# A change to a kernel

A Trainium2 kernel in Tile for eight cores. Each change is traced through the code before it is run; then its result is given, and at the end why.

## The inputs

From the reference program:

~~~python
D_MODEL = 1024
BATCH = 1
SEQ = 256
DEPTH = 1
HEAD_DIM = 64
N_MIX_HEADS = D_MODEL // HEAD_DIM
GLA_HEADS = N_MIX_HEADS // 4
MOBA_HEADS = N_MIX_HEADS // 2
RWKV_HEADS = N_MIX_HEADS - GLA_HEADS - MOBA_HEADS
GLA_W = GLA_HEADS * HEAD_DIM
MOBA_W = MOBA_HEADS * HEAD_DIM
RWKV_W = RWKV_HEADS * HEAD_DIM
D_MIX = GLA_W + MOBA_W + RWKV_W
GLA_LOWRANK = 16
GLA_TAU = 16.0
GLA_CHUNK = 64
MOBA_BLOCK = 256
MOBA_TOPK = 3
Q_CHUNK = 128
RWKV_LORA = 32
RWKV_GN_EPS = 64e-5
N_BUCKETS = 32
MAX_DISTANCE = 4096
LN_EPS = 1e-5
DN_ALPHA = (2.0 * DEPTH) ** 0.25
DN_BETA = (8.0 * DEPTH) ** -0.25
GLA_COLS = 4 * GLA_W + GLA_LOWRANK
MOBA_COLS = 4 * MOBA_W
RWKV_COLS = 4 * RWKV_W + 2 * RWKV_LORA
D_IN = GLA_COLS + MOBA_COLS + RWKV_COLS
kernel_name = "hymba_style_gla_moba_rwkv7_deepnorm"
_drawn_inputs = setup_float32
def setup_float32(seed: int = 0) -> dict:
    key = jax.random.key(0)
    ks = jax.random.split(key, 20)
    L = DEPTH
    f32 = jnp.float32
    nrm = lambda k_, shp: jax.random.normal(k_, shp, f32)
    col_scale = jnp.ones((D_IN,), f32)
    for start, width in ((2 * GLA_W, GLA_W), (GLA_COLS + 2 * MOBA_W, MOBA_W),
                         (GLA_COLS + MOBA_COLS + 2 * RWKV_W, RWKV_W)):
        col_scale = col_scale.at[start:start + width].set(DN_BETA)
    return {
        "x": nrm(ks[0], (BATCH, SEQ, D_MODEL)),
        "w_in": nrm(ks[1], (L, D_MODEL, D_IN)) * D_MODEL ** -0.5 * col_scale,
        "w_out": nrm(ks[2], (L, D_MIX, D_MODEL)) * D_MIX ** -0.5 * DN_BETA,
        "gla_a_up": nrm(ks[3], (L, GLA_LOWRANK, GLA_W)) * GLA_LOWRANK ** -0.5,
        "gla_a_bias": nrm(ks[4], (L, GLA_W)) * 0.5,
        "gla_norm_w": 1.0 + 0.05 * nrm(ks[5], (L, HEAD_DIM)),
        "moba_rel_bias": nrm(ks[6], (N_BUCKETS, MOBA_HEADS)) * 0.5,
        "rwkv_mu": jax.random.uniform(ks[7], (L, RWKV_COLS), f32),
        "rwkv_w_up": nrm(ks[8], (L, RWKV_LORA, RWKV_W)) * 0.1,
        "rwkv_w0": jax.random.uniform(ks[9], (L, RWKV_W), f32, -6.0, 1.0),
        "rwkv_a_up": nrm(ks[10], (L, RWKV_LORA, RWKV_W)) * 0.5 * RWKV_LORA ** -0.5,
        "rwkv_a0": nrm(ks[11], (L, RWKV_W)) * 0.5,
        "rwkv_k_k": 0.85 + 0.05 * nrm(ks[12], (L, RWKV_W)),
        "rwkv_k_a": 1.0 + 0.05 * nrm(ks[13], (L, RWKV_W)),
        "rwkv_r_k": nrm(ks[14], (L, RWKV_W)) * 0.1,
        "rwkv_gn_w": 1.0 + 0.05 * nrm(ks[15], (L, RWKV_W)),
        "rwkv_gn_b": 0.02 * nrm(ks[16], (L, RWKV_W)),
        "ln_w": 1.0 + 0.05 * nrm(ks[17], (L, D_MODEL)),
        "ln_b": 0.02 * nrm(ks[18], (L, D_MODEL)),
    }
def setup_float32(seed=0):
    import zlib
    import numpy as np
    out = dict(_drawn_inputs(seed))
    spreads = {}
    factors = {'gla_a_up': 3.992,
     'gla_norm_w': 6.822,
     'moba_rel_bias': 5.266,
     'rwkv_w_up': 8.0,
     'rwkv_k_k': 43.324,
     'rwkv_k_a': 7.393,
     'rwkv_r_k': 4.068,
     'rwkv_gn_w': 8.0,
     'rwkv_gn_b': 40.774,
     'ln_b': 2.909}
    for name, (base, spread) in spreads.items():
        noise = np.random.default_rng([zlib.crc32(name.encode()), seed]).standard_normal(out[name].shape)
        drawn = base * np.exp(spread * noise) if base else spread * noise
        out[name] = jnp.asarray(drawn.astype(out[name].dtype))
    for name, factor in factors.items():
        out[name] = (out[name] * factor).astype(out[name].dtype)
    return out
def setup_inputs():
    return {k: jnp.asarray(v).astype(jnp.bfloat16) for k, v in setup_float32(0).items()}
~~~

## The kernel

This version passes the check below. Parts that the changes do not touch are left out, as marked.

~~~python
import numpy as np
import ml_dtypes
from concourse import mybir
import concourse.bass as bass
from concourse.libnrt import PhysicalAddress, get_dma_mask_from_physical, logical_to_physical_core_id
BF = mybir.dt.bfloat16
F32 = mybir.dt.float32
A = mybir.AluOpType
AF = mybir.ActivationFunctionType
C0 = 0.5 * float(np.exp(-0.5))
ALPHA = float(2.0 ** 0.25)
LN_EPS = 1e-5
GN_EPS = 64e-5
GROUPS = [list(range(8))]
def input_shard_spec():
    h4 = ("core_b", "hbm")
    return {
        "gla_a_up": (None, None, h4),
        "gla_a_bias": (None, h4),
        "moba_rel_bias": (None, h4),
        "rwkv_w_up": (None, None, h4),
        "rwkv_w0": (None, h4),
# ... lines 23 to 29 left out
    }
def route(arm, other):
    base = arm.logical - arm.logical % 8
    to = PhysicalAddress.from_phys(logical_to_physical_core_id(base))
    mask = get_dma_mask_from_physical(arm.pa.phys, to.phys)
    peer = get_dma_mask_from_physical(logical_to_physical_core_id(base + other), to.phys)
    return dict(pid=to.pnc, routing_id=to.rid, dma_engine_mask=mask), bin(peer).count("1")
def _consts():
    i = np.arange(128)
    t, s = i[:, None], i[None, :]
    same16 = (t // 16) == (s // 16)
    hi = np.float32(ALPHA).astype(ml_dtypes.bfloat16).astype(np.float32)
    blocks = [
        t == s,
        s == t + 64,
        t <= s,
        (s == t) * hi,
        (s == t) * (ALPHA - hi),
# ... lines 48 to 54 left out
    one = np.concatenate([np.asarray(m, np.float32) for m in blocks], axis=1)
    two = np.zeros((128, 640), np.float32)
# ... lines 57 to 63 left out
def kernel(tc, ins, outs):
# ... lines 65 to 68 left out
    c1_d = nc.inline_tensor(c1, name="const_a")
    c2_d = nc.inline_tensor(c2, name="const_b")
    pid = nc.partition_id()
    wv = w_in[0].rearrange("(c p) e -> p c e", p=128)
    with (
        tc.sbuf_pool(name="sb", bufs=1) as sb,
        tc.psum_pool(name="ps", bufs=1) as ps,
        tc.tile_pool(name="dr", bufs=1, space=bass.MemoryType.DRAM) as dr,
    ):
        def bank(k, shape, dt=F32, name=None):
            return ps.tile(shape, dt, name=name or f"bank{k}", tag=f"bank{k}")
        cA = sb.tile([128, 1408], BF, name="cA")
        cB = sb.tile([128, 640], BF, name="cB")
        xp = sb.tile([128, 4, 2, 256], BF, name="xp")
        xT = sb.tile([128, 8, 258], BF, name="xT")
# ... lines 84 to 90 left out
        rows_b = sb.tile([5, 128], BF, name="rows_b")
# ... lines 92 to 96 left out
        nc.vector.memset(xT[:, :, 0:2], 0.0)
        def warm(n, k=0, w=512):
            wp = bank(k, [128, 512], name="wp")
            for _ in range(n):
                nc.tensor.matmul(wp[:, 0:w], lhsT=wz[:, 0:128], rhs=wz[:, 0:w], start=True, stop=True)
        def front(act):
            warm(3)
            for j in range(4):
                for dd in range(2):
                    pt = bank((6, 7, 4, 5)[2 * (j % 2) + dd], [128, 256], BF, name="pt")
                    for t in range(2):
                        nc.tensor.transpose(pt[:, 128 * t:128 * t + 128], xp[:, j, t, 128 * dd:128 * dd + 128], ident)
                    if dd and act:
                        nc.scalar.copy(xT[:, 2 * j + dd, 2:258], pt[:])
                    else:
                        nc.vector.tensor_copy(xT[:, 2 * j + dd, 2:258], pt[:])
        oM = sb.tile([128, 256], BF, name="oM")
        oL = sb.tile([128, 256], BF, name="oL")
        wz = sb.tile([128, 512], BF, name="wz")
        nc.vector.memset(wz[:], 0.0)
        every = sb.tile([128, 8, 256], BF, name="every")
        nc.vector.memset(every[:], 0.0)
        epsc = sb.tile([128, 2], F32, name="epsc")
        nc.vector.memset(epsc[:, 0:1], 0.0)
        nc.vector.memset(epsc[:, 1:2], 256.0 * LN_EPS)
        wm = sb.tile([128, 4, 1024], BF, name="wm")
        wl = sb.tile([128, 4, 1024], BF, name="wl")
        xr = sb.tile([128, 256], BF, name="xr")
        lnb = sb.tile([128, 2, 256], BF, name="lnb")
        gm = sb.tile([128, 128], F32, name="gm")
        def proj(o, w, c, lo, n):
            m = w.shape[2]
            for j in range(8):
                nc.tensor.matmul(o, lhsT=w[:, j, :], rhs=xT[:, j, lo:lo + n], start=(j == 0), stop=(j == 7),
                                 tile_position=(0, 64 * c) if m == 64 else None)
        def proj_chunks(o, w, shift):
            for j in range(8):
                for c in range(2):
                    lo, n = (128 * c + 1, 129) if shift else (128 * c + 2, 128)
                    nc.tensor.matmul(o[64 * c:64 * c + 64, 0:n], lhsT=w[:, j, :], rhs=xT[:, j, lo:lo + n],
                                     start=(j == 0), stop=(j == 7), tile_position=(0, 64 * c))
        def tail_loads():
            nc.sync.dma_start(out=wm[:], in_=w_out[0, 256:768].rearrange("(r p) n -> p r n", p=128))
            nc.sync.dma_start(out=wl[0:64], in_=w_out[0, 0:256].rearrange("(r p) n -> p r n", p=64))
            for j in range(4):
                nc.sync.dma_start(out=xr[32 * j:32 * j + 32, :], in_=x[0, bass.ds(pid * 32, 32), 256 * j:256 * j + 256])
            for i, nme in enumerate(("ln_w", "ln_b")):
                a = ins[nme][0]
                nc.sync.dma_start(out=lnb[:, i, :], in_=bass.AP(a.tensor, a.offset, [[256, 4], [0, 32], [1, 256]]))
            nc.sync.dma_start(out=wl[64:128], in_=w_out[0, 768:1024].rearrange("(r p) n -> p r n", p=64))
        with tc.If(pid < 4) as cond:
            gla_moba(nc, tc, sb, bank, dr, ins, pid, wv, cA, cB, c1_d, c2_d, front, proj, proj_chunks, xT, oM, oL, gm, tail_loads)
        with cond.Else():
            rwkv(nc, tc, sb, bank, ins, pid, wv, cA, cB, c1_d, c2_d, front, warm, proj_chunks, xT, oM, oL, gm, wm, rows_b, tail_loads)
        y = [bank(i, [128, 128], name=f"y{i}") for i in range(2)]
        rM = sb.tile([128, 8, 32], BF, name="rM")
        rL = sb.tile([128, 12, 32], BF, name="rL")
        with tc.collective(replica_groups=GROUPS, shared_outs=[rM[:], rL[:]], sems=3) as cc:
            sends = ((rM[:], oM[:]), (rL[0:64, 4:12, :], oL[0:64]), (rL[64:128, 0:8, :], oL[64:128]))
            for (dst, src), s in zip(sends, cc.sems):
                cc.remote_dma_broadcast_einops(dst, src, remote_sem=s, rearrange="R p (S t) -> S p R t")
            for (dst, src), s in zip(sends, cc.sems):
                cc.wait_inc(s, 16, acquire=[dst])
        for hf in range(2):
            for i in range(2):
                nc.tensor.matmul(y[hf][:], lhsT=cA[:, 384 + 128 * i:512 + 128 * i], rhs=xr[:, 128 * hf:128 * hf + 128],
                                 start=(i == 0), stop=False, skip_group_check=True)
        for hf in range(2):
            for r_, w_, base in ((rM, wm, 0), (rL, wl, 4)):
                for r in range(4):
                    for j in range(4):
# ... lines 168 to 170 left out
        with tc.manual_schedule(engines={mybir.EngineType.DVE, mybir.EngineType.Activation, mybir.EngineType.PE}):
            st = sb.tile([128, 2, 2], F32, name="st")
            junk = sb.tile([128, 2, 128], BF, name="junk")
            yw = sb.tile([128, 256], F32, name="yw")
            gst = bank(2, [128, 2], name="gst")
            nc.tensor.matmul(gst[:], lhsT=gm[:], rhs=epsc[:], start=True, stop=False)
            for hf in range(2):
# ... lines 178 to 180 left out
                nc.vector.tensor_tensor(yw[:, sl], y[hf][:], lnb[:, 0, sl], op=A.mult)
                nc.tensor.matmul(gst[:], lhsT=gm[:], rhs=st[:, hf], start=False, stop=(hf == 1))
            gs = sb.tile([128, 4], F32, name="gs")
            nc.vector.tensor_scalar(gs[:, 0:2], gst[:], -1.0, None, op0=A.mult)
            nc.vector.scalar_tensor_tensor(gs[:, 2:3], gs[:, 0:1], gs[:, 0:1], gs[:, 1:2], op0=A.mult, op1=A.add)
            nc.scalar.activation(gs[:, 2:3], gs[:, 2:3], AF.Abs_reciprocal_sqrt, scale=-1.0)
            zo = sb.tile([128, 256], BF, name="zo")
            nc.vector.scalar_tensor_tensor(yw[:], lnb[:, 0, :], gs[:, 0:1], yw[:], op0=A.mult, op1=A.add)
            nc.vector.scalar_tensor_tensor(zo[:], yw[:], gs[:, 2:3], lnb[:, 1, :], op0=A.mult, op1=A.add)
        with tc.collective(replica_groups=GROUPS, shared_outs=[every[:]], sems=2) as cc:
            for arm in tc.SwitchCoreId([mybir.EngineType.Pool], n=128):
                rank = arm.logical % 8
                send, _ = route(arm, 0)
                for i, s in enumerate(cc.sems):
                    p = slice(64 * i, 64 * i + 64)
                    cc.remote_dma(every[p, rank, :], zo[p], remote_sem=s, **send)
                if rank == 0:
                    total = sum(route(arm, r)[1] for r in range(8))
                    for i, s in enumerate(cc.sems):
                        cc.wait_inc(s, total, acquire=[every[64 * i:64 * i + 64]])
        for j in range(4):
            eng = nc.sync if j % 2 else nc.scalar
            eng.dma_start(out=out[0, :, 256 * j:256 * j + 256].rearrange("(r t) n -> t r n", r=8),
                          in_=every[32 * j:32 * j + 32])
def gla_moba(nc, tc, sb, bank, dr, ins, pid, wv, cA, cB, c1_d, c2_d, front, proj, proj_chunks, xT, oM, oL, gm, tail_loads):
    ident = cA[:, 0:128]
    half = lambda c: slice(64 * c, 64 * c + 64)
    wq = sb.tile([128, 8, 128], BF, name="wq")
    wk = sb.tile([128, 8, 128], BF, name="wk")
    wvv = sb.tile([128, 8, 128], BF, name="wvv")
    wg = sb.tile([128, 8, 128], BF, name="wg")
    lw = sb.tile([128, 8, 16], BF, name="lw")
    lin = [sb.tile([128, 8, 64], BF, name=f"lin{q}") for q in range(4)]
    T = sb.tile([128, 2, 256], BF, name="T")
    vd = dr.tile([2, 384], BF, name="vd")
    vda = vd[:]
    rb = sb.tile([32, 2], BF, name="rb")
    prow = sb.tile([1, 128], BF, name="prow")
    aup = sb.tile([128, 64], BF, name="aup")
    nwb = sb.tile([128, 2, 64], BF, name="nwb")
    one1 = sb.tile([1, 1], BF, name="one1")
    vr = sb.tile([2, 384], BF, name="vr")
    cs = sb.tile([128, 129], F32, name="cs")
    ba, ua, na = (ins[n][0] for n in ("gla_a_bias", "gla_a_up", "gla_norm_w"))
    with tc.manual_schedule():
        nc.scalar.preload_act_table_set("natural_log_exp_and_others")
        nc.gpsimd.dma_start(out=nwb[:], in_=bass.AP(na.tensor, na.offset, [[0, 128], [0, 2], [1, 64]]))
        nc.gpsimd.dma_start(out=cB[:, 512:640], in_=c2_d[:, 512:640])
        nc.gpsimd.dma_start(out=cB[:, 0:128], in_=c2_d[:, 0:128])
        nc.gpsimd.memset(oL[64:128], 0.0)
        ldl = lambda q: nc.sync.dma_start(out=lin[q][:], in_=wv[:, :, bass.ds(pid * 64 + 256 * q, 64)])
        ldm = lambda w, lo: nc.sync.dma_start(out=w[:], in_=wv[:, :, bass.ds(pid * 128 + lo, 128)])
        nc.sync.dma_start(out=lw[:], in_=wv[:, :, 1024:1040])
        nc.sync.dma_start(out=prow[:], in_=bass.AP(ba.tensor, ba.offset, [[64, 1], [0, 2], [1, 64]]))
        for c in range(2):
            nc.sync.dma_start(out=aup[64 * c:64 * c + 16, :], in_=ua)
        nc.sync.dma_start(out=rb[:], in_=ins["moba_rel_bias"][:, :])
        nc.sync.dma_start(out=cB[0:32, 256:512], in_=c2_d[0:32, 256:512])
        ldl(1)
        ldm(wq, 1040)
        ldl(0)
        ldm(wk, 1552)
        nc.vector.memset(vr[:, 256:384], -1.0e30)
        nc.vector.memset(one1[:], 1.0)
        epsb = sb.tile([128, 1], F32, name="epsb")
        nc.vector.memset(epsb[:], LN_EPS)
# ... lines 247 to 249 left out
        for j in range(8):
            for c in range(2):
                nc.tensor.matmul(plw[64 * c:64 * c + 16, :], lhsT=lw[:, j, :], rhs=xT[:, j, 128 * c + 2:128 * c + 130],
                                 start=(j == 0), stop=(j == 7), tile_position=(0, 64 * c))
        pab = bank(3, [128, 1], name="pab")
        nc.tensor.matmul(pab[:], lhsT=prow[:], rhs=one1[:], start=True, stop=True)
        vb = bank(0, [2, 256], name="vb")
        nc.tensor.matmul(vb[:], lhsT=rb[:], rhs=cB[0:32, 256:512], start=True, stop=True)
        adn = sb.tile([128, 128], BF, name="adn")
        nc.vector.tensor_copy(adn[0:16, :], plw[0:16, :])
        nc.scalar.copy(adn[64:80, :], plw[64:80, :])
        abias = sb.tile([128, 1], F32, name="abias")
        nc.vector.tensor_copy(abias[:], pab[:])
        nc.vector.tensor_copy(vr[:, 0:256], vb[:])
        nc.sync.dma_start(out=vd[:], in_=vr[:])
        ldl(2)
        nc.sync.dma_start(out=T[:], in_=bass.AP(vda.tensor, vda.offset, [[1, 128], [384, 2], [1, 256]]))
        nc.sync.dma_start(out=cA[:, 128:640], in_=c1_d[:, 128:640])
        ldl(3)
        ldm(wvv, 2064)
        ldm(wg, 2576)
        tail_loads()
        pz = bank(2, [128, 128], name="pz")
        for c in range(2):
# ... lines 274 to 277 left out
        az = sb.tile([128, 128], F32, name="az")
        mz = sb.tile([128, 128], F32, name="mz")
# ... lines 280 to 284 left out
        u = sb.tile([128, 128], F32, name="u")
        nc.vector.tensor_scalar(u[:], cs[:, 1:129], cs[:, 64:65], 1280.0, op0=A.subtract, op1=A.min)
        nc.vector.tensor_scalar(u[:], u[:], -1280.0, None, op0=A.max)
        e1 = sb.tile([128, 128], F32, name="ge1")
        e2 = sb.tile([128, 128], F32, name="ge2")
        em = sb.tile([128, 1], F32, name="gem")
        el = sb.tile([128, 1], BF, name="gel")
        nc.scalar.activation(e2[:], u[:], AF.Exp, scale=-1.0 / 16)
        nc.scalar.activation(e1[:], u[:], AF.Exp, scale=1.0 / 16)
        nc.scalar.activation(em[:], cs[:, 64:65], AF.Exp, scale=1.0 / 16)
        nc.gpsimd.tensor_copy(el[:], e1[:, 127:128])
        nc.gpsimd.tensor_copy(gm[:], cB[:, 0:128])
        pq = bank(5, [128, 256], name="pq")
        proj(pq[:], wq, 0, 2, 256)
        qs = sb.tile([128, 256], BF, name="qs")
        nc.scalar.mul(qs[:], pq[:], 0.125)
        pgq = bank(6, [128, 128], name="pgq")
        proj_chunks(pgq, lin[0], False)
        qt = sb.tile([128, 128], BF, name="qt")
        kh = sb.tile([128, 128], BF, name="gkh")
# ... lines 305 to 308 left out
        ks = sb.tile([128, 256], BF, name="ks")
# ... lines 310 to 312 left out
        khT = sb.tile([128, 64], BF, name="gkhT")
# ... lines 314 to 321 left out
        vT = sb.tile([128, 2, 64], BF, name="gvT")
        nc.scalar.copy(vT[:], pgv[:])
        nmx = sb.tile([128, 4], F32, name="nmx")
        sm = sb.tile([128, 4], F32, name="sm")
        P = sb.tile([128, 2, 384], BF, name="P")
        blocks = ((0, 128), (128, 384))
        sc = [bank(5 + h, [128, 384], name="sc") for h in range(2)]
        def scores(h):
            tp = (64 * h, 0)
            for b, (l, r) in enumerate(blocks):
                nc.tensor.matmul(sc[h][:, l:r], lhsT=qs[half(h), 128 * b:128 * b + 128], rhs=ks[half(h), 0:r - l], start=True, stop=False, tile_position=tp)
                nc.tensor.matmul(sc[h][:, l:r], lhsT=cB[:, 512:640], rhs=T[:, h, 128 - 128 * b:256], start=False, stop=True)
        def softmax(h):
            for b, (l, r) in enumerate(blocks):
                i = 2 * h + b
                nc.vector.tensor_reduce(nmx[:, i:i + 1], sc[h][:, l:r], axis=mybir.AxisListType.X, op=A.max, negate=True)
                nc.scalar.activation(P[:, h, l:r], sc[h][:, l:r], AF.Exp, bias=nmx[:, i:i + 1], accum_out=sm[:, i:i + 1])
        PTg = sb.tile([128, 2, 128], BF, name="PTg")
# ... lines 340 to 348 left out
        psh = bank(4, [128, 1], name="psh")
# ... lines 350 to 352 left out
        scl = sb.tile([128, 1], F32, name="gscl")
        nc.vector.tensor_tensor(scl[:], psh[:], em[:], op=A.mult)
        S1 = sb.tile([128, 64], BF, name="gS1")
# ... lines 356 to 368 left out
        ss = sb.tile([128, 2], F32, name="gss")
        junk = sb.tile([128, 128], F32, name="gjunk")
# ... lines 371 to 374 left out
        rs = sb.tile([128, 4], F32, name="rs")
        nc.vector.reciprocal(rs[:], sm[:])
        for h in range(2):
            for b, (l, r) in enumerate(blocks):
                nc.vector.tensor_scalar(P[:, h, l:r], P[:, h, l:r], rs[:, 2 * h + b:2 * h + b + 1], None, op0=A.mult)
        ptp = [bank((0, 5)[h], [128, 384], BF, name="ptp") for h in range(2)]
        for h in range(2):
            for b in range(3):
                nc.tensor.transpose(ptp[h][:, 128 * b:128 * b + 128], P[:, h, 128 * b:128 * b + 128], ident)
        sgg = gput()
        f1 = sb.tile([128, 128], F32, name="gf1")
        nc.gpsimd.tensor_tensor(f1[:], sgg[:], nwb[:].rearrange("p a b -> p (a b)"), op=A.mult)
        pg = bank(7, [128, 256], name="pg")
        proj(pg[:], wg, 0, 2, 256)
        vs = sb.tile([128, 2, 128], BF, name="vs")
        nc.scalar.copy(vs[:], pv[:])
        PT = sb.tile([128, 2, 384], BF, name="PT")
        nc.scalar.copy(PT[:, 0, :], ptp[0][:])
        nc.vector.tensor_copy(PT[:, 1, :], ptp[1][:])
        og = sb.tile([128, 128], BF, name="og")
        for c in range(2):
            nc.vector.scalar_tensor_tensor(og[:, half(c)], pY[c][:], ss[:, c:c + 1], f1[:, half(c)], op0=A.mult, op1=A.mult)
        mg, mt, mput = silu_parts(nc, sb, pg[:], [128, 256], "mg")
        mg()
        mt()
        po = bank(6, [128, 256], name="po")
        for h in range(2):
            tp = (0, 64 * h)
# ... lines 403 to 405 left out
        pto = bank(1, [64, 256], BF, name="gpto")
        for c in range(2):
            nc.tensor.transpose(pto[:, 128 * c:128 * c + 128], og[:, half(c)], ident)
        nc.vector.tensor_copy(oL[0:64], pto[:])
        sg = mput()
        nc.scalar.preload_act_table_set("abs_reciprocal_sqrt_and_small")
        nc.vector.tensor_tensor(oM[:], po[:], sg[:], op=A.mult)
def silu_parts(nc, sb, src, shape, tag, scale=1.0):
    t = sb.tile(shape, F32, name=f"sl_{tag}")
    o = sb.tile(shape, F32, name=f"so_{tag}")
    def clamp():
        nc.vector.tensor_scalar(t[:], src, -80.0, None, op0=A.max)
    def sigmoid():
        nc.scalar.activation(t[:], t[:], AF.Exp, scale=-1.0)
        nc.scalar.activation(t[:], t[:], AF.Ln, bias=1.0)
        nc.scalar.activation(t[:], t[:], AF.Exp, scale=-1.0)
    def put():
        nc.vector.scalar_tensor_tensor(o[:], t[:], scale, src, op0=A.mult, op1=A.mult)
        return o
    return clamp, sigmoid, put
def rwkv(nc, tc, sb, bank, ins, pid, wv, cA, cB, c1_d, c2_d, front, warm, proj_chunks, xT, oM, oL, gm, wm, rows_b, tail_loads):
    ident = cA[:, 0:128]
    W = {q: sb.tile([128, 8, 64], BF, name=f"w_{q}") for q in ("l", "r", "k", "v", "g")}
    base = {"r": 3088, "k": 3344, "v": 3600, "g": 3856}
    ld = lambda q: nc.sync.dma_start(out=W[q][:], in_=wv[:, :, bass.ds(pid * 64 + (base[q] - 256), 64)])
    rows_a = sb.tile([4, 128], BF, name="rows_a")
    rows_c = sb.tile([3, 128], BF, name="rows_c")
    wup = sb.tile([128, 64], BF, name="wup")
    muv = ins["rwkv_mu"][0, 0:1024].rearrange("(q x) -> q x", q=4)
    off = nc.s_assert_within(pid * 64 - 256, 0, 192)
    with tc.manual_schedule():
# ... lines 437 to 450 left out
        blk2 = sb.tile([128, 2], BF, name="blk2")
        cpm = sb.tile([128, 2], F32, name="cpm")
        cs = sb.tile([128, 129], F32, name="rcs")
        ones = sb.tile([128, 128], F32, name="ones")
# ... lines 455 to 461 left out
        gne = sb.tile([128, 1], F32, name="gne")
# ... lines 463 to 475 left out
        hB = sb.tile([128, 8], F32, name="hB")
        omk = sb.tile([128, 2], F32, name="omk")
        par = sb.tile([128, 5], F32, name="par")
        d1 = sb.tile([128, 5], F32, name="d1")
# ... lines 480 to 487 left out
        q = {}
        def proj_part(nme, pb, lo, hi):
            for j in range(lo, hi):
                for c in range(2):
                    nc.tensor.matmul(pb[64 * c:64 * c + 64, 0:129], lhsT=W[nme][:, j, :], rhs=xT[:, j, 128 * c + 1:128 * c + 130],
                                     start=(j == 0), stop=(j == 7), tile_position=(0, 64 * c))
        def shift_proj(nme, k):
            pb = bank(k, [128, 129], name=f"p_{nme}")
            proj_part(nme, pb, 0, 8)
            return pb
        def mix_a(nme, i, pb):
            m = sb.tile([128, 128], F32, name=f"m_{nme}")
            nc.scalar.activation(m[:], pb[:, 0:128], AF.Identity, scale=par[:, i:i + 1])
            return m
        def mix_b(nme, i, pb, m, dt):
            t = sb.tile([128, 128], dt, name=f"q_{nme}")
            nc.vector.scalar_tensor_tensor(t[:], pb[:, 1:129], d1[:, i:i + 1], m[:], op0=A.mult, op1=A.add)
            q[nme] = t
        f32t = lambda nme, n=128: sb.tile([128, n], F32, name=nme)
# ... lines 507 to 509 left out
        lt = sb.tile([128, 128], BF, name="lt")
# ... lines 511 to 528 left out
        sq = sb.tile([128, 128], BF, name="sq")
        nc.scalar.activation(sq[:], k[:], AF.Square, scale=hB[:, 2:3])
        nc.scalar.activation(ta[:], pda[1][:], AF.Tanh, scale=0.5, bias=hB[:, 1:2])
        pg = shift_proj("g", 5)
# ... lines 533 to 538 left out
        rnb = sb.tile([128, 2], BF, name="rnb")
# ... lines 540 to 548 left out
            nc.tensor.matmul(rnB[64 * c:64 * c + 64, :], lhsT=rnb[:, c:c + 1].to_broadcast([128, 64]), rhs=ident,
                             start=True, stop=True, tile_position=(0, 64 * c))
        proj_part("v", pv, 4, 8)
        kr = f32t("kr")
        nc.vector.scalar_tensor_tensor(kr[:], rnB[:], -0.5, kq[:], op0=A.mult, op1=A.mult)
        e1 = f32t("re1", 129)
        e2 = f32t("re2")
        em = f32t("rem", 1)
        el = sb.tile([128, 1], BF, name="rel")
        nc.scalar.activation(e1[:], cs[:], AF.Exp, scale=-C0, bias=bm[:, 0:1])
# ... lines 559 to 564 left out
        at = sb.tile([128, 128], BF, name="at")
        bh = sb.tile([128, 128], BF, name="bh")
        kh = sb.tile([128, 128], BF, name="kh")
        rt = sb.tile([128, 128], BF, name="rt")
# ... lines 569 to 581 left out
        mm = lambda o, l, r_, st=True, sp=True, tp=None: nc.tensor.matmul(o, lhsT=l, rhs=r_, start=st, stop=sp, tile_position=tp)
        def addmm(o, base_, l, r_):
            mm(o, ident, base_, True, False)
            mm(o, l, r_, False, True)
        half = lambda c: slice(64 * c, 64 * c + 64)
        pA = [bank(c, [128, 3, 128], name=f"pA{c}") for c in range(2)]
        dd = [sb.tile([128, 2, 128], BF, name=f"dd{c}") for c in range(2)]
        lo_ = [sb.tile([128, 128], BF, name=f"lo{c}") for c in range(2)]
        ak = [sb.tile([128, 128], BF, name=f"ak{c}") for c in range(2)]
# ... lines 591 to 603 left out
        D, DT = [dd[c][:, 0] for c in range(2)], [dd[c][:, 1] for c in range(2)]
        Q = [None, None]
        for c in range(2):
            t = sb.tile([128, 128], BF, name=f"q0{c}")
            nc.gpsimd.tensor_tensor(t[:], DT[c], ident, op=A.add)
            Q[c] = t[:]
        nc.vector.tensor_scalar(hB[:, 4:7], ppc[:], 0.5, None, op0=A.mult)
        pw = lambda c, n: bank(4 + c, [128, 2, 128], name=f"pw{n}_{c}")
        pq = lambda c, n: bank(c, [128, 128], name=f"pq{n}_{c}")
        sbt = lambda nme, c, n=128: sb.tile([128, n], BF, name=f"{nme}_{c}")
        both = range(2)
        def power(P, n, pair=True, tr=False):
            out = []
            for c in both:
                o = pw(c, n)
                p, pt = P[c]
                if pair or not tr:
                    mm(o[:, 0], pt, p)
                if pair or tr:
                    mm(o[:, 1 if pair else 0], p, pt)
                out.append(o)
            return out
        def take(ps_, n, pair=True):
            out = []
            for c in both:
                w = 256 if pair else 128
                t = sbt(f"P{n}", c, w)
                nc.scalar.copy(t[:], ps_[c][:].rearrange("p a b -> p (a b)")[:, 0:w])
                out.append((t[:, 0:128], t[:, 128:256]) if pair else (t[:], None))
            return out
        def apply(Q, L, n):
            out = []
            for c in both:
                w = Q[c].shape[1]
                o = pq(c, n)
                mm(o[:, 0:w], L[c], Q[c])
                out.append(o)
            return out
        def add(Q, ps_, n):
            out = []
            for c in both:
                w = Q[c].shape[1]
                t = sbt(f"Q{n}", c, w)
                nc.vector.tensor_tensor(t[:], ps_[c][:, 0:w], Q[c], op=A.add)
                out.append(t[:])
            return out
        P = [(D[c], DT[c]) for c in both]
        o = power(P, 1)
        proj_part("r", pr, 3, 8)
        P = take(o, 1)
        nc.scalar.activation(sgm[:], g[:], AF.Tanh, scale=0.5)
        for c in both:
            nc.vector.tensor_tensor(lo_[c][:], pA[c][:, 0], cA[:, 896:1024], op=A.mult)
        vT = sb.tile([128, 128], BF, name="vT")
        rr = [sb.tile([128, 64 + 64 * c], BF, name=f"rr{c}") for c in both]
        kb = sb.tile([128, 2, 64], BF, name="kb")
# ... lines 660 to 667 left out
        P = take(o, 2)
        mr_ = mix_a("r", 0, pr)
        Q = add(Q, oq, 2)
        mix_b("r", 0, pr, mr_, F32)
        r = q["r"]
        nc.gpsimd.tensor_tensor(rt[:], r[:], e1[:, 1:129], op=A.mult)
        rkr = sb.tile([128, 128], BF, name="rkr")
        nc.gpsimd.tensor_tensor(rkr[:], r[:], km[:], op=A.mult)
        nc.vector.tensor_copy(vT[:], pvc[:])
        pB = [bank(2 + c, [128, 2, 128], name=f"pB{c}") for c in both]
        o = power(P, 3, pair=False)
        oq = apply(Q, [P[c][0] for c in both], 3)
        pkv = bank(6, [128, 128], name="pkv")
        for c in both:
            mm(pkv[:, half(c)], ak[c][:], vT[:, half(c)])
        P = take(o, 3, pair=False)
        for c in both:
            nc.scalar.copy(rr[c][:, 0:64], pkv[:, half(c)])
        Q = add(Q, oq, 3)
        nc.vector.tensor_copy(rr[1][:, 64:128], ptr[:, 3])
        sg2 = sb.tile([128, 128], BF, name="sg2")
        nc.vector.scalar_tensor_tensor(sg2[:], sgm[:], 1.0, g[:], op0=A.add, op1=A.mult)
        oq = apply(Q, [P[c][0] for c in both], 4)
        for c in both:
            mm(pB[c][:, 0], bh[half(c)], rt[half(c)], tp=(64 * c, 0))
            mm(pB[c][:, 1], kh[half(c)], rt[half(c)], tp=(64 * c, 0))
        Q = add(Q, oq, 4)
        R = [rr[c][:] for c in both]
        bor = sb.tile([128, 128], BF, name="bor")
        nc.gpsimd.tensor_scalar(bor[:], cA[:, 1152:1280], hB[:, 4:5], None, op0=A.mult)
        sgw = sb.tile([128, 128], BF, name="sgw")
        nc.gpsimd.tensor_scalar(sgw[:], sg2[:], hB[:, 5:6], None, op0=A.mult)
        o = [pw(c, 5) for c in both]
        for c in both:
            mm(o[c][:, 0], Q[c], lo_[c][:])
            mm(o[c][:, 1], lo_[c][:], Q[c])
        oq = [pq(c, 5) for c in both]
        nR = (64, 128)
        for c in both:
            mm(oq[c][:, 0:nR[c]], Q[c], R[c])
        nc.scalar.copy(kb[:], ptr[:, 0:2])
        P = take(o, 5)
        R = [sbt("R5", c, nR[c])[:] for c in both]
        for c in both:
            nc.vector.tensor_copy(R[c], oq[c][:, 0:nR[c]])
        ab = [sb.tile([128, 2, 128], BF, name=f"ab{c}") for c in both]
        abm = cA[:, None, 256:384].to_broadcast([128, 2, 128])
        nc.vector.tensor_tensor(ab[0][:], pB[0][:], abm, op=A.mult)
        pf = bank(7, [128, 128], BF, name="pf")
        nc.tensor.transpose(pf[:], sgw[:], ident)
        o = power(P, 6)
        oq = apply(R, [P[c][1] for c in both], 6)
        pbo = bank(6, [128, 128], name="pbo")
        mm(pbo[:], bor[:], rkr[:])
        P = take(o, 6)
        f1 = sb.tile([128, 128], BF, name="rf1")
        nc.scalar.copy(f1[:], pf[:])
        R = add(R, oq, 6)
        nc.vector.tensor_tensor(ab[1][:], pB[1][:], abm, op=A.mult)
        o = power(P, 7, pair=False, tr=True)
        oq = apply(R, [P[c][1] for c in both], 7)
        psh = bank(7, [128, 1], name="rpsh")
        mm(psh[:], cA[:, 128:256], el[:])
        P = take(o, 7, pair=False)
        nc.scalar.preload_act_table_set("abs_reciprocal_sqrt_and_small")
        R = add(R, oq, 7)
        scl = sb.tile([128, 1], F32, name="rscl")
        nc.vector.tensor_tensor(scl[:], psh[:], em[:], op=A.mult)
        f2 = sb.tile([128, 128], F32, name="rf2")
        nc.vector.tensor_tensor(f2[:], pbo[:], v[:], op=A.mult)
        nc.gpsimd.tensor_copy(gm[:], cB[:, 0:128])
        pn = bank(2, [128, 64], name="rpn")
        mm(pn[64:128, :], kb[:, 0], vT[:, 0:64], True, False, (0, 64))
        pG = bank(3, [128, 128], name="rpG")
        mm(pG[64:128, :], ident[:, 64:128], rt[:], True, False, (0, 64))
        oq = apply(R, [P[c][0] for c in both], 8)
        X = add(R, oq, 8)
# ... lines 745 to 749 left out
        S1 = sb.tile([128, 64], BF, name="rS1")
        nc.vector.tensor_scalar(S1[64:128, :], pn[64:128, :], scl[64:128, :], None, op0=A.mult)
        G = sb.tile([128, 128], BF, name="rG_")
        nc.vector.tensor_copy(G[64:128, :], pG[64:128, :])
        mm(pY[1][:], ab[1][:, 1], vT[:, 64:128], True, False)
        mm(pY[1][:], ab[1][:, 0], X[1][:, 0:64], False, False)
        mm(pY[1][:], G[64:128, :], S1[64:128, :], False, True, (64, 0))
        f3 = sb.tile([128, 128], BF, name="rf3")
        pto = [bank(c, [128, 128], name=f"rpto{c}") for c in both]
        st = sb.tile([128, 2, 6], F32, name="rst")
        mv = sb.tile([128, 2, 2], F32, name="rmv")
        rs = sb.tile([128, 2], F32, name="rrs")
        on = sb.tile([128, 128], BF, name="on")
# ... lines 763 to 775 left out
~~~

## The check

Each version is built for the chip and then run in the instruction-level simulator with its race detector on. The run must end, and the outputs must be finite and agree with the reference within bounds. A version can fail by a data race, a semaphore race, a deadlock, NaN or inf, wrong values, a read of memory that it has not written, or a refusal by the build. The simulator fills memory that was never written with NaN and refuses most reads of bytes that still belong to an earlier tile. Tile gives a tile its slot at its first write; tiles of one tag take their slots in the order in which the code first writes them, while other ready work may be reordered; a deadlock over slots is found when the kernel is built.

## Change 1, to the kernel above

~~~diff
--- before.py
+++ after.py
@@ -114,7 +114,7 @@
         oL = sb.tile([128, 256], BF, name="oL")
         wz = sb.tile([128, 512], BF, name="wz")
         nc.vector.memset(wz[:], 0.0)
-        every = sb.tile([128, 8, 256], BF, name="every")
+        every = sb.tile([128, 2, 8, 128], BF, name="every")
         nc.vector.memset(every[:], 0.0)
         epsc = sb.tile([128, 2], F32, name="epsc")
         nc.vector.memset(epsc[:, 0:1], 0.0)
@@ -145,9 +145,9 @@
                 nc.sync.dma_start(out=lnb[:, i, :], in_=bass.AP(a.tensor, a.offset, [[256, 4], [0, 32], [1, 256]]))
             nc.sync.dma_start(out=wl[64:128], in_=w_out[0, 768:1024].rearrange("(r p) n -> p r n", p=64))
         with tc.If(pid < 4) as cond:
-            gla_moba(nc, tc, sb, bank, dr, ins, pid, wv, cA, cB, c1_d, c2_d, front, proj, proj_chunks, xT, oM, oL, gm, tail_loads)
+            gla_moba(nc, tc, sb, bank, dr, ins, pid, wv, cA, cB, c1_d, c2_d, front, warm, proj, proj_chunks, xT, oM, oL, gm, tail_loads)
         with cond.Else():
-            rwkv(nc, tc, sb, bank, ins, pid, wv, cA, cB, c1_d, c2_d, front, warm, proj_chunks, xT, oM, oL, gm, wm, rows_b, tail_loads)
+            rwkv(nc, tc, sb, bank, ins, pid, wv, cA, cB, c1_d, c2_d, front, warm, wz, proj_chunks, xT, oM, oL, gm, wm, rows_b, tail_loads)
         y = [bank(i, [128, 128], name=f"y{i}") for i in range(2)]
         rM = sb.tile([128, 8, 32], BF, name="rM")
         rL = sb.tile([128, 12, 32], BF, name="rL")
@@ -157,6 +157,7 @@
                 cc.remote_dma_broadcast_einops(dst, src, remote_sem=s, rearrange="R p (S t) -> S p R t")
             for (dst, src), s in zip(sends, cc.sems):
                 cc.wait_inc(s, 16, acquire=[dst])
+        warm(6, 3)
         for hf in range(2):
             for i in range(2):
                 nc.tensor.matmul(y[hf][:], lhsT=cA[:, 384 + 128 * i:512 + 128 * i], rhs=xr[:, 128 * hf:128 * hf + 128],
@@ -184,25 +185,28 @@
             nc.vector.tensor_scalar(gs[:, 0:2], gst[:], -1.0, None, op0=A.mult)
             nc.vector.scalar_tensor_tensor(gs[:, 2:3], gs[:, 0:1], gs[:, 0:1], gs[:, 1:2], op0=A.mult, op1=A.add)
             nc.scalar.activation(gs[:, 2:3], gs[:, 2:3], AF.Abs_reciprocal_sqrt, scale=-1.0)
-            zo = sb.tile([128, 256], BF, name="zo")
-            nc.vector.scalar_tensor_tensor(yw[:], lnb[:, 0, :], gs[:, 0:1], yw[:], op0=A.mult, op1=A.add)
-            nc.vector.scalar_tensor_tensor(zo[:], yw[:], gs[:, 2:3], lnb[:, 1, :], op0=A.mult, op1=A.add)
+            zo = sb.tile([128, 2, 128], BF, name="zo")
+            for hf in range(2):
+                sl = slice(128 * hf, 128 * hf + 128)
+                nc.vector.scalar_tensor_tensor(yw[:, sl], lnb[:, 0, sl], gs[:, 0:1], yw[:, sl], op0=A.mult, op1=A.add)
+                nc.vector.scalar_tensor_tensor(zo[:, hf], yw[:, sl], gs[:, 2:3], lnb[:, 1, sl], op0=A.mult, op1=A.add)
         with tc.collective(replica_groups=GROUPS, shared_outs=[every[:]], sems=2) as cc:
             for arm in tc.SwitchCoreId([mybir.EngineType.Pool], n=128):
                 rank = arm.logical % 8
                 send, _ = route(arm, 0)
                 for i, s in enumerate(cc.sems):
-                    p = slice(64 * i, 64 * i + 64)
-                    cc.remote_dma(every[p, rank, :], zo[p], remote_sem=s, **send)
+                    cc.remote_dma(every[:, i, rank, :], zo[:, i], remote_sem=s, **send)
                 if rank == 0:
                     total = sum(route(arm, r)[1] for r in range(8))
                     for i, s in enumerate(cc.sems):
-                        cc.wait_inc(s, total, acquire=[every[64 * i:64 * i + 64]])
-        for j in range(4):
-            eng = nc.sync if j % 2 else nc.scalar
-            eng.dma_start(out=out[0, :, 256 * j:256 * j + 256].rearrange("(r t) n -> t r n", r=8),
-                          in_=every[32 * j:32 * j + 32])
-def gla_moba(nc, tc, sb, bank, dr, ins, pid, wv, cA, cB, c1_d, c2_d, front, proj, proj_chunks, xT, oM, oL, gm, tail_loads):
+                        cc.wait_inc(s, total, acquire=[every[:, i]])
+        for hf in range(2):
+            for j in range(4):
+                eng = nc.sync if j % 2 else nc.scalar
+                lo = 256 * j + 128 * hf
+                eng.dma_start(out=out[0, :, lo:lo + 128].rearrange("(r t) n -> t r n", r=8),
+                              in_=every[32 * j:32 * j + 32, hf])
+def gla_moba(nc, tc, sb, bank, dr, ins, pid, wv, cA, cB, c1_d, c2_d, front, warm, proj, proj_chunks, xT, oM, oL, gm, tail_loads):
     ident = cA[:, 0:128]
     half = lambda c: slice(64 * c, 64 * c + 64)
     wq = sb.tile([128, 8, 128], BF, name="wq")
@@ -224,22 +228,26 @@
     ba, ua, na = (ins[n][0] for n in ("gla_a_bias", "gla_a_up", "gla_norm_w"))
     with tc.manual_schedule():
         nc.scalar.preload_act_table_set("natural_log_exp_and_others")
+        nc.gpsimd.dma_start(out=rb[:], in_=ins["moba_rel_bias"][:, :])
+        nc.gpsimd.dma_start(out=cB[0:32, 256:512], in_=c2_d[0:32, 256:512])
+        nc.gpsimd.memset(oL[64:128], 0.0)
         nc.gpsimd.dma_start(out=nwb[:], in_=bass.AP(na.tensor, na.offset, [[0, 128], [0, 2], [1, 64]]))
         nc.gpsimd.dma_start(out=cB[:, 512:640], in_=c2_d[:, 512:640])
-        nc.gpsimd.dma_start(out=cB[:, 0:128], in_=c2_d[:, 0:128])
-        nc.gpsimd.memset(oL[64:128], 0.0)
         ldl = lambda q: nc.sync.dma_start(out=lin[q][:], in_=wv[:, :, bass.ds(pid * 64 + 256 * q, 64)])
         ldm = lambda w, lo: nc.sync.dma_start(out=w[:], in_=wv[:, :, bass.ds(pid * 128 + lo, 128)])
         nc.sync.dma_start(out=lw[:], in_=wv[:, :, 1024:1040])
         nc.sync.dma_start(out=prow[:], in_=bass.AP(ba.tensor, ba.offset, [[64, 1], [0, 2], [1, 64]]))
         for c in range(2):
             nc.sync.dma_start(out=aup[64 * c:64 * c + 16, :], in_=ua)
-        nc.sync.dma_start(out=rb[:], in_=ins["moba_rel_bias"][:, :])
-        nc.sync.dma_start(out=cB[0:32, 256:512], in_=c2_d[0:32, 256:512])
         ldl(1)
         ldm(wq, 1040)
         ldl(0)
         ldm(wk, 1552)
+        ldl(2)
+        nc.sync.dma_start(out=cA[:, 128:640], in_=c1_d[:, 128:640])
+        ldl(3)
+        ldm(wvv, 2064)
+        ldm(wg, 2576)
         nc.vector.memset(vr[:, 256:384], -1.0e30)
         nc.vector.memset(one1[:], 1.0)
         epsb = sb.tile([128, 1], F32, name="epsb")
@@ -251,6 +259,7 @@
             for c in range(2):
                 nc.tensor.matmul(plw[64 * c:64 * c + 16, :], lhsT=lw[:, j, :], rhs=xT[:, j, 128 * c + 2:128 * c + 130],
                                  start=(j == 0), stop=(j == 7), tile_position=(0, 64 * c))
+        warm(2, 6)
         pab = bank(3, [128, 1], name="pab")
         nc.tensor.matmul(pab[:], lhsT=prow[:], rhs=one1[:], start=True, stop=True)
         vb = bank(0, [2, 256], name="vb")
@@ -261,13 +270,9 @@
         abias = sb.tile([128, 1], F32, name="abias")
         nc.vector.tensor_copy(abias[:], pab[:])
         nc.vector.tensor_copy(vr[:, 0:256], vb[:])
-        nc.sync.dma_start(out=vd[:], in_=vr[:])
-        ldl(2)
-        nc.sync.dma_start(out=T[:], in_=bass.AP(vda.tensor, vda.offset, [[1, 128], [384, 2], [1, 256]]))
-        nc.sync.dma_start(out=cA[:, 128:640], in_=c1_d[:, 128:640])
-        ldl(3)
-        ldm(wvv, 2064)
-        ldm(wg, 2576)
+        nc.gpsimd.dma_start(out=vd[:], in_=vr[:])
+        nc.gpsimd.dma_start(out=cB[:, 0:128], in_=c2_d[:, 0:128])
+        nc.gpsimd.dma_start(out=T[:], in_=bass.AP(vda.tensor, vda.offset, [[1, 128], [384, 2], [1, 256]]))
         tail_loads()
         pz = bank(2, [128, 128], name="pz")
         for c in range(2):
@@ -294,6 +299,7 @@
         nc.scalar.activation(em[:], cs[:, 64:65], AF.Exp, scale=1.0 / 16)
         nc.gpsimd.tensor_copy(el[:], e1[:, 127:128])
         nc.gpsimd.tensor_copy(gm[:], cB[:, 0:128])
+        warm(3, 6)
         pq = bank(5, [128, 256], name="pq")
         proj(pq[:], wq, 0, 2, 256)
         qs = sb.tile([128, 256], BF, name="qs")
@@ -331,8 +337,9 @@
             for b, (l, r) in enumerate(blocks):
                 nc.tensor.matmul(sc[h][:, l:r], lhsT=qs[half(h), 128 * b:128 * b + 128], rhs=ks[half(h), 0:r - l], start=True, stop=False, tile_position=tp)
                 nc.tensor.matmul(sc[h][:, l:r], lhsT=cB[:, 512:640], rhs=T[:, h, 128 - 128 * b:256], start=False, stop=True)
-        def softmax(h):
-            for b, (l, r) in enumerate(blocks):
+        def softmax(b):
+            l, r = blocks[b]
+            for h in range(2):
                 i = 2 * h + b
                 nc.vector.tensor_reduce(nmx[:, i:i + 1], sc[h][:, l:r], axis=mybir.AxisListType.X, op=A.max, negate=True)
                 nc.scalar.activation(P[:, h, l:r], sc[h][:, l:r], AF.Exp, bias=nmx[:, i:i + 1], accum_out=sm[:, i:i + 1])
@@ -377,6 +384,8 @@
         for h in range(2):
             for b, (l, r) in enumerate(blocks):
                 nc.vector.tensor_scalar(P[:, h, l:r], P[:, h, l:r], rs[:, 2 * h + b:2 * h + b + 1], None, op0=A.mult)
+        pg = bank(7, [128, 256], name="pg")
+        proj(pg[:], wg, 0, 2, 256)
         ptp = [bank((0, 5)[h], [128, 384], BF, name="ptp") for h in range(2)]
         for h in range(2):
             for b in range(3):
@@ -384,19 +393,18 @@
         sgg = gput()
         f1 = sb.tile([128, 128], F32, name="gf1")
         nc.gpsimd.tensor_tensor(f1[:], sgg[:], nwb[:].rearrange("p a b -> p (a b)"), op=A.mult)
-        pg = bank(7, [128, 256], name="pg")
-        proj(pg[:], wg, 0, 2, 256)
+        mg, mt, mput = silu_parts(nc, sb, pg[:], [128, 256], "mg")
+        mg()
+        mt()
         vs = sb.tile([128, 2, 128], BF, name="vs")
         nc.scalar.copy(vs[:], pv[:])
         PT = sb.tile([128, 2, 384], BF, name="PT")
         nc.scalar.copy(PT[:, 0, :], ptp[0][:])
         nc.vector.tensor_copy(PT[:, 1, :], ptp[1][:])
+        sg = mput()
         og = sb.tile([128, 128], BF, name="og")
         for c in range(2):
             nc.vector.scalar_tensor_tensor(og[:, half(c)], pY[c][:], ss[:, c:c + 1], f1[:, half(c)], op0=A.mult, op1=A.mult)
-        mg, mt, mput = silu_parts(nc, sb, pg[:], [128, 256], "mg")
-        mg()
-        mt()
         po = bank(6, [128, 256], name="po")
         for h in range(2):
             tp = (0, 64 * h)
@@ -406,8 +414,8 @@
         pto = bank(1, [64, 256], BF, name="gpto")
         for c in range(2):
             nc.tensor.transpose(pto[:, 128 * c:128 * c + 128], og[:, half(c)], ident)
+        warm(8, 4)
         nc.vector.tensor_copy(oL[0:64], pto[:])
-        sg = mput()
         nc.scalar.preload_act_table_set("abs_reciprocal_sqrt_and_small")
         nc.vector.tensor_tensor(oM[:], po[:], sg[:], op=A.mult)
 def silu_parts(nc, sb, src, shape, tag, scale=1.0):
@@ -423,7 +431,7 @@
         nc.vector.scalar_tensor_tensor(o[:], t[:], scale, src, op0=A.mult, op1=A.mult)
         return o
     return clamp, sigmoid, put
-def rwkv(nc, tc, sb, bank, ins, pid, wv, cA, cB, c1_d, c2_d, front, warm, proj_chunks, xT, oM, oL, gm, wm, rows_b, tail_loads):
+def rwkv(nc, tc, sb, bank, ins, pid, wv, cA, cB, c1_d, c2_d, front, warm, wz, proj_chunks, xT, oM, oL, gm, wm, rows_b, tail_loads):
     ident = cA[:, 0:128]
     W = {q: sb.tile([128, 8, 64], BF, name=f"w_{q}") for q in ("l", "r", "k", "v", "g")}
     base = {"r": 3088, "k": 3344, "v": 3600, "g": 3856}
@@ -549,6 +557,7 @@
             nc.tensor.matmul(rnB[64 * c:64 * c + 64, :], lhsT=rnb[:, c:c + 1].to_broadcast([128, 64]), rhs=ident,
                              start=True, stop=True, tile_position=(0, 64 * c))
         proj_part("v", pv, 4, 8)
+        warm(2, 2)
         kr = f32t("kr")
         nc.vector.scalar_tensor_tensor(kr[:], rnB[:], -0.5, kq[:], op0=A.mult, op1=A.mult)
         e1 = f32t("re1", 129)
@@ -608,6 +617,8 @@
             nc.gpsimd.tensor_tensor(t[:], DT[c], ident, op=A.add)
             Q[c] = t[:]
         nc.vector.tensor_scalar(hB[:, 4:7], ppc[:], 0.5, None, op0=A.mult)
+        wp = bank(2, [128, 512], name="wp2")
+        fill = lambda n=256: mm(wp[:, 0:n], wz[:, 0:128], wz[:, 0:n])
         pw = lambda c, n: bank(4 + c, [128, 2, 128], name=f"pw{n}_{c}")
         pq = lambda c, n: bank(c, [128, 128], name=f"pq{n}_{c}")
         sbt = lambda nme, c, n=128: sb.tile([128, n], BF, name=f"{nme}_{c}")
@@ -674,7 +685,8 @@
         rkr = sb.tile([128, 128], BF, name="rkr")
         nc.gpsimd.tensor_tensor(rkr[:], r[:], km[:], op=A.mult)
         nc.vector.tensor_copy(vT[:], pvc[:])
-        pB = [bank(2 + c, [128, 2, 128], name=f"pB{c}") for c in both]
+        pBt = bank(3, [128, 2, 2, 128], name="pB")
+        pB = [pBt[:, c] for c in both]
         o = power(P, 3, pair=False)
         oq = apply(Q, [P[c][0] for c in both], 3)
         pkv = bank(6, [128, 128], name="pkv")
@@ -688,6 +700,7 @@
         sg2 = sb.tile([128, 128], BF, name="sg2")
         nc.vector.scalar_tensor_tensor(sg2[:], sgm[:], 1.0, g[:], op0=A.add, op1=A.mult)
         oq = apply(Q, [P[c][0] for c in both], 4)
+        fill(128)
         for c in both:
             mm(pB[c][:, 0], bh[half(c)], rt[half(c)], tp=(64 * c, 0))
             mm(pB[c][:, 1], kh[half(c)], rt[half(c)], tp=(64 * c, 0))
@@ -705,6 +718,7 @@
         nR = (64, 128)
         for c in both:
             mm(oq[c][:, 0:nR[c]], Q[c], R[c])
+        fill(128)
         nc.scalar.copy(kb[:], ptr[:, 0:2])
         P = take(o, 5)
         R = [sbt("R5", c, nR[c])[:] for c in both]
@@ -712,20 +726,22 @@
             nc.vector.tensor_copy(R[c], oq[c][:, 0:nR[c]])
         ab = [sb.tile([128, 2, 128], BF, name=f"ab{c}") for c in both]
         abm = cA[:, None, 256:384].to_broadcast([128, 2, 128])
-        nc.vector.tensor_tensor(ab[0][:], pB[0][:], abm, op=A.mult)
+        nc.vector.tensor_tensor(ab[0][:], pB[0], abm, op=A.mult)
         pf = bank(7, [128, 128], BF, name="pf")
         nc.tensor.transpose(pf[:], sgw[:], ident)
         o = power(P, 6)
         oq = apply(R, [P[c][1] for c in both], 6)
+        fill(128)
         pbo = bank(6, [128, 128], name="pbo")
         mm(pbo[:], bor[:], rkr[:])
         P = take(o, 6)
         f1 = sb.tile([128, 128], BF, name="rf1")
         nc.scalar.copy(f1[:], pf[:])
         R = add(R, oq, 6)
-        nc.vector.tensor_tensor(ab[1][:], pB[1][:], abm, op=A.mult)
+        nc.vector.tensor_tensor(ab[1][:], pB[1], abm, op=A.mult)
         o = power(P, 7, pair=False, tr=True)
         oq = apply(R, [P[c][1] for c in both], 7)
+        fill()
         psh = bank(7, [128, 1], name="rpsh")
         mm(psh[:], cA[:, 128:256], el[:])
         P = take(o, 7, pair=False)
@@ -755,6 +771,7 @@
         mm(pY[1][:], ab[1][:, 0], X[1][:, 0:64], False, False)
         mm(pY[1][:], G[64:128, :], S1[64:128, :], False, True, (64, 0))
         f3 = sb.tile([128, 128], BF, name="rf3")
+        warm(3, 6)
         pto = [bank(c, [128, 128], name=f"rpto{c}") for c in both]
         st = sb.tile([128, 2, 6], F32, name="rst")
         mv = sb.tile([128, 2, 2], F32, name="rmv")
~~~

### Trace

1. Hunks in order.
- `every` becomes [128, 2, 8, 128]; same 4096 bytes per partition.
- `warm` is passed to `gla_moba`, `wz` to `rwkv`.
- `warm(6, 3)` after the first collective: bank3.
- `zo` becomes [128, 2, 128], written per half; the sends, waits and output DMAs go by half.
- gla: the `rb` and `cB` loads move to the Pool queue; `ldl(2)`, `cA`, `ldl(3)`, `wvv`, `wg` go earlier; the `vd` and `T` DMAs move to Pool.
- gla: `warm(2, 6)`, `warm(3, 6)`, `warm(8, 4)`; `softmax` takes a block instead of a head; `pg` and its silu move earlier (bank7).
- rwkv: `warm(2, 2)`, `warm(3, 6)`; `wp2` in bank2 with four `fill` calls; `pB` becomes one tile `pBt` in bank3 instead of banks 2 and 3.

2. Does the final exchange still cover and count correctly? Trip i=0 sends `zo[:, 0]` (128 partitions by 128 elements) into `every[:, 0, rank, :]`, and i=1 the other half. Ranks 0 to 7 fill index 2 disjointly. Each semaphore still receives one send per rank, and `total` sums the same eight mask counts; the count depends on the masks, not on the slice. `acquire=[every[:, i]]` names exactly the bytes sent under semaphore i. The output trip hf=1, j=3 has lo = 896; the destination is (32, 8, 128) and the source `every[96:128, 1]` is (32, 8, 128). Shapes agree for hf=0, j=0 as well.

3. Is `zo` fully written before it is sent? hf=0 writes `zo[:, 0]` from `yw[:, 0:128]`, hf=1 writes `zo[:, 1]` from `yw[:, 128:256]`. Both `yw` halves were written by the `tensor_tensor` with `lnb[:, 0, sl]`. `sl` is redefined inside the new loop. Closed.

4. Does `T` read `vd` before it lands? Both DMAs are now issued from Pool, and the Trainium skill's page on DMA bandwidth and descriptors warns that one queue does not order a read behind a write. `vd` is a pool tile, and `T` reads it through `bass.AP(vda.tensor, ...)`, the same form as before, so the dependence rests on the tile's access tracking and not on the queue. The `cB[:, 0:128]` load now follows `vd`; its printed reader is `nc.gpsimd.tensor_copy(gm[:], cB[:, 0:128])`, later in the text. `rb` and `cB[0:32, 256:512]` are issued before the `vb` matmul. The early `cA` load leaves columns 0:128 (`ident`) alone.

5. Can the gla warm-ups stall? `warm(2, 6)` follows `front`, whose bank6 `pt` tiles are drained by copies. `warm(3, 6)` comes before `pgq`, also bank6, and writes a tile that nobody reads. `warm(8, 4)` comes after `psh` in bank4 has been read by `scl` and `pv`, the later tile there, has been copied to `vs`. No printed line makes any of these readers depend on later PE work.

6. Does `softmax(b)` read scores not yet written? It now reads `sc[0]` and `sc[1]` in one call. The calls lie in lines left out; if `scores(1)` stood after the first `softmax`, `sc[1]` would be unwritten. This cannot be settled and is not used as a finding.

7. Does `pg`'s earlier place collide on bank7? Its preceding tile is in lines left out, perhaps the source of `gput()`. Even so, `gput` on VectorE follows only the `P` scalings and needs nothing from `pg`; whether the builder takes it so is not shown. The sequence `mg()`, `mt()`, `mput()` keeps its order, and `pg` is not overwritten by a printed tile before `mput`.

8. `fill` in rwkv: `mm(wp[:, 0:n], wz[:, 0:128], wz[:, 0:n])`. `mm` is defined above, and `wz` is zeroed. `wp2` takes its slot at the first `fill(128)`, after `apply(Q, ..., 4)`. The old `pB[0]` took bank2 one statement later, so bank2's earlier tenant had to be gone by then. The last `fill()` follows `oq` 7; `pn = bank(2, ...)` comes after it. The tag order holds. `warm(2, 2)` earlier depends on tenants of bank2 in lines left out. The late `warm(3, 6)` follows `f2`, the reader of `pbo`.

9. `pBt = bank(3, [128, 2, 2, 128])` holds 512 fp32 values, 2048 bytes: exactly one bank, so `pB[0]` is bytes 0 to 1023 and `pB[1]` bytes 1024 to 2047 of the same bank. The writers:
`mm(pB[c][:, 0], bh[half(c)], rt[half(c)], tp=(64 * c, 0))` and
`mm(pB[c][:, 1], kh[half(c)], rt[half(c)], tp=(64 * c, 0))`.
c=0: operands on partitions 0 to 63, tile position (0, 0), outputs on all 128 partitions, columns 0:128 and 128:256 of the bank. c=1: operands on partitions 64 to 127, tile position (64, 0), outputs again on all 128 partitions, columns 256:384 and 384:512. The two pairs stand back to back on PE with no wait.

10. Are these two pairs ordered against each other? Their row groups are disjoint, so they can run in the array together: the Trainium skill's TensorE page describes matmuls in distinct row groups as concurrent, starting about 4 ns apart. Its PSUM page says different row tiles may not access one bank at the same time, that software must synchronise them, and that disjoint columns do not help; at 4 or more columns it reports error 1004. Here each writes 128 columns in all four quadrants. Tile gives two TensorE instructions on one tile queue order only, which does not cover row tiles. Before the change, banks 2 and 3 kept c=0 and c=1 apart, as `sc[h]` in banks 5 and 6 does. Nothing printed separates the second c=0 matmul from the first c=1 matmul. Finding: a PSUM bank conflict between row tiles 0 and 64 in bank 3.

11. Does accumulation add a second fault there? All four matmuls use start and stop, so cleared bits in the bank lose no partial sum. The `ab[0]` and `ab[1]` readers on VectorE wait on the tile. Only the conflict remains.

12. Does `warm(6, 3)` meet the same problem? It uses full rows into bank3, and `y` uses banks 0 and 1. No row tiles are involved.

13. Weighing: the row-tile conflict in `pBt` follows from printed lines on every schedule, since the two pairs are adjacent on PE. The unseen `softmax` calls and the tenants of banks 2 and 7 are lesser doubts. The forecast is that the version fails with a PSUM bank conflict at the `pB` matmuls in the rwkv branch.

Verdict before the run: it fails with a data race (chance of passing: 12 in 100).

### Result

The version failed with a data race.

~~~text
concourse.bass_interp.WorkerRaceCondition: Worker process crashed during simulation: 5 (exit code 1), 6 (exit code 1), 7 (exit code 1), 8 (exit code 1)
Worker 5 raised bass_rust.PsumBankConflict: PSUM bank conflict (core 4): PE WRITE(pB_876) and the earlier PE WRITE(pB_876) both use PSUM bank 6, partitions 0-31, and nothing orders them: the earlier instruction is PE instruction #316 and engine PE is only synchronized with PE instructions through #302. PSUM collision: two Tensor Engine matmuls from different row tiles (stationary operands at SBUF partitions 0 and 64, tiling mode 64x128) write the same PSUM bank quadrant (partitions 0-127 and 0-127) without ordering. The PE array runs different row tiles of one tiling mode concurrently; on trn2 [cut]
Prior Instruction I-907 :  PE Matmult out=[dt.float32@pB_876_set+128:[[512, 128], [1, 128]]] in=[dt.bfloat16@rt_770_set:[[128, 64], [1, 128]], dt.bfloat16@kh_769_set:[[128, 64], [1, 128]]] start_tensor_calc=True stop_tensor_calc=True tile_size=(64, 128) tile_position=(0, 0) ldweights=False  layer=timed_kernel
Current Instruction I-908 :  PE Matmult out=[dt.float32@pB_876_set+256:[[512, 128], [1, 128]]] in=[dt.bfloat16@rt_770_set+8192:[[128, 64], [1, 128]], dt.bfloat16@bh_768_set+8192:[[128, 64], [1, 128]]] start_tensor_calc=True stop_tensor_calc=True tile_size=(64, 128) tile_position=(64, 0) ldweights=False  layer=timed_kernel
Prior Instruction Traceback:
File "kernel.py", line 150, in kernel
rwkv(nc, tc, sb, bank, ins, pid, wv, cA, cB, c1_d, c2_d, front, warm, wz, proj_chunks, xT, oM, oL, gm, wm, rows_b, tail_loads)
File "kernel.py", line 706, in rwkv
mm(pB[c][:, 1], kh[half(c)], rt[half(c)], tp=(64 * c, 0))
File "kernel.py", line 591, in <lambda>
mm = lambda o, l, r_, st=True, sp=True, tp=None: nc.tensor.matmul(o, lhsT=l, r
~~~

## Trying a fix

Steps 9 and 10 found this fault: PE #316 (I-907, row tile 0) and I-908 (row tile 64) write `pB_876` in one bank, PE being synchronized only through #302. `pB` needs two banks again, so three `fill` calls must avoid bank2's live tile.

~~~diff
--- before.py
+++ after.py
@@ -618,6 +618,5 @@
             Q[c] = t[:]
         nc.vector.tensor_scalar(hB[:, 4:7], ppc[:], 0.5, None, op0=A.mult)
-        wp = bank(2, [128, 512], name="wp2")
-        fill = lambda n=256: mm(wp[:, 0:n], wz[:, 0:128], wz[:, 0:n])
+        fill = lambda n=256, k=2: mm(bank(k, [128, 512], name="wp2")[:, 0:n], wz[:, 0:128], wz[:, 0:n])
         pw = lambda c, n: bank(4 + c, [128, 2, 128], name=f"pw{n}_{c}")
         pq = lambda c, n: bank(c, [128, 128], name=f"pq{n}_{c}")
@@ -686,6 +685,5 @@
         nc.gpsimd.tensor_tensor(rkr[:], r[:], km[:], op=A.mult)
         nc.vector.tensor_copy(vT[:], pvc[:])
-        pBt = bank(3, [128, 2, 2, 128], name="pB")
-        pB = [pBt[:, c] for c in both]
+        pB = [bank(2 + c, [128, 2, 128], name=f"pB{c}")[:] for c in both]
         o = power(P, 3, pair=False)
         oq = apply(Q, [P[c][0] for c in both], 3)
@@ -719,5 +717,5 @@
         for c in both:
             mm(oq[c][:, 0:nR[c]], Q[c], R[c])
-        fill(128)
+        fill(128, 6)
         nc.scalar.copy(kb[:], ptr[:, 0:2])
         P = take(o, 5)
@@ -732,5 +730,5 @@
         o = power(P, 6)
         oq = apply(R, [P[c][1] for c in both], 6)
-        fill(128)
+        fill(128, 6)
         pbo = bank(6, [128, 128], name="pbo")
         mm(pbo[:], bor[:], rkr[:])
~~~

Each row tile of `pB` now has its own bank. The first fill leaves bank2 before `pB[0]` enters; the next two use bank6 between the `rr` copies of `pkv` and the write of `pbo`; the last uses bank2 after `ab[0]` has read it and before `pn`. All these waits look backward, so no deadlock is expected. The main risk is a second fault in left-out lines, such as the `softmax` calls. Chance of passing: 82 in 100.

The patched version passed the check.

The patched version passed, so the write conflict is gone; it was not run on a chip. The patch cures the fault and keeps all four `fill` calls, giving up only the merged `pBt` tile. Three `fill` calls follow the first write of `pB[0]`, but only the second stands before the `ab[0]` read in the text; the patch moves the second and the third to bank6 and leaves the fourth in bank2. No run tested the two moves to bank6 alone.

## Why change 1 failed

The deciding rule stands in the message and on the Trainium skill's PSUM page: matmuls from different row tiles of one tiling mode may not write one bank quadrant unless something orders them, and queue order is not enough. Before the change, `bank(2 + c, ...)` kept the two row tiles in separate banks. A chip would be harmed: that page reports error 1004 from four fp32 columns per matmul, and these write 128.

The trace in hindsight. Steps 9 and 10 decided it, down to the very pair of matmuls reported. Step 10's "disjoint columns do not help" holds, though the PSUM page measures it for two different engines; for row tiles it follows from the page's limit of one bank and quadrant, which these writes share. Steps 6, 7 and 8 left doubts over `softmax`, the earlier tenant of bank7 and `warm(2, 2)`. The patched version keeps those edits and passed, so under this check none of them hid a second fault, and step 11's finding of no further fault in accumulation agrees with the run.

To carry over. When PSUM tiles are merged to free a bank, list the `tile_position` row of every matmul that writes the merged tile: writes from different row tiles of one tiling mode into one bank quadrant need ordering or separate banks, even with disjoint columns.
